# A change to a kernel

A Trainium2 kernel in raw Bass. Each change is traced through the code before it is run; then its result is given, and at the end why.

## The inputs

From the reference program:

~~~python
D_MODEL = 2048
BATCH = 1
SEQ = 256
DEPTH = 1
HEAD_DIM = 128
N_MIX_HEADS = D_MODEL // HEAD_DIM
A_HEADS = N_MIX_HEADS // 4
B_HEADS = (N_MIX_HEADS - A_HEADS) // 2
C_HEADS = N_MIX_HEADS - A_HEADS - B_HEADS
A_DK = HEAD_DIM
A_DV = HEAD_DIM
A_W = A_HEADS * A_DK
B_W = B_HEADS * HEAD_DIM
C_W = C_HEADS * HEAD_DIM
MIX_W = A_W + B_W + C_W
IN_SPLITS = [A_W, A_W, A_W, A_W, B_W, B_W, B_W, B_HEADS, C_W, C_W, C_W]
IN_COLS = sum(IN_SPLITS)
A_CHUNK = 64
B_Q_BLOCK = 128
C_BLOCK = 256
C_TOPK = 3
C_Q_BLOCK = 64
D_FF = 5632
CONV_W = 3
PLE_DIM = 256
EPS = 1e-6
TINY = 1e-30
NEG = -1e30
MIX_WIDTH = D_MODEL
BLOCK = 128
SWA_HEADS = 16
SWA_KV_HEADS = 2
SWA_HEAD_DIM = 64
SWA_GROUP = SWA_HEADS // SWA_KV_HEADS
WINDOW = 128
REL_BUCKETS = 32
REL_MAX_DIST = 128
MLA_HEADS = 8
MLA_Q_RANK = 384
MLA_KV_RANK = 128
MLA_NOPE_DIM = 128
MLA_ROPE_DIM = 64
MLA_V_DIM = 128
MLA_QK_DIM = MLA_NOPE_DIM + MLA_ROPE_DIM
ROPE_THETA = 10000.0
D_FF_2 = 4 * D_MODEL
OFF_SWA_Q = 0
def setup_inputs(seed=0):
    out = dict(first_inputs(seed))
    for name, value in second_inputs(seed + 1).items():
        if name != "x":
            out[name + "_2"] = value
    return out
def setup_inputs(seed=0):
    import zlib
    import numpy as np
    out = dict(_drawn_inputs(seed))
    spreads = {}
    factors = {'attn_norm': 3.946,
     'fox_bf': 4.395,
     'hgrn_onorm': 8.0,
     'fox_qnorm': 8.0,
     'fox_knorm': 8.0,
     'moba_qnorm': 8.0,
     'moba_knorm': 8.0,
     'ffn_norm': 4.233,
     'conv_b': 8.0,
     'ple_norm': 64.0,
     'b_mod_2': 5.096,
     'attn_norm_g_2': 8.0,
     'swa_sinks_2': 200.0,
     'rel_bias_2': 12.301,
     'mla_q_norm_g_2': 31.587,
     'mla_kv_norm_g_2': 38.469,
     'mlp_norm_g_2': 22.836,
     'final_norm_g_2': 21.845}
    for name, (base, spread) in spreads.items():
        noise = np.random.default_rng([zlib.crc32(name.encode()), seed]).standard_normal(out[name].shape)
        drawn = base * np.exp(spread * noise) if base else spread * noise
        out[name] = __import__('jax').numpy.asarray(drawn.astype(out[name].dtype))
    for name, factor in factors.items():
        out[name] = (out[name] * factor).astype(out[name].dtype)
    return out
~~~

## The kernel

This version passes the check below. Parts that the changes do not touch are left out, as marked.

~~~python
from contextlib import ExitStack
import numpy as np
import concourse.bass as bass
from concourse import mybir
F32 = mybir.dt.float32
F32R = mybir.dt.float32r
ACT = mybir.ActivationFunctionType
ALU = mybir.AluOpType
AX = mybir.AxisListType
P = 128
T = 256
DM = 2048
KB = DM // P
EPS = 1e-6
TINY = 1e-30
NEG = -1e30
HD = 128
A_H, B_H, C_H = 4, 6, 6
D_FF = 5632
D_FF2 = 8192
SWA_H, SWA_D, SWA_KV = 16, 64, 2
MLA_H, MLA_N, MLA_R = 8, 128, 64
MLA_QR, MLA_KVR = 384, 128
REL = 32
LVL = [1, 2, 4, 8, 16, 32, 64]
LN_SPLIT = 2.0 ** -40
SLOPES = [float(np.float32(2.0) ** np.float32(-8.0 * (i + 1) / C_H)) for i in range(C_H)]
CH = 8
NC1 = D_FF // (CH * P)
CH_LAST = D_FF // P - CH * NC1
NC2 = D_FF2 // (CH * P)
U_A, U_B, U_C = 16, 19, 18
U_OUT = 8
U_FFN1 = 3 * D_FF // P
# ... lines 35 to 40 stand in the diff
HS = 4
LOOK = 3
NMOD = 2 * 6 * KB
MOD_SLOTS = 2
COLS = {}
_n = 0
for _name, _k in (("attn", 16), ("ffn", 16), ("ple", 16), ("attn2", 16), ("mlp2", 16), ("final", 16),
                  ("fq", 1), ("fk", 1), ("mq", 1), ("mk", 1), ("onorm", 1), ("lb", 4),
                  ("qn", 3), ("kvn", 1), ("bf", 1), ("sink", 16), ("eps", 1), ("bmod", 96), ("conv", 4 * (D_FF // P))):
    COLS[_name] = (_n, _k)
    _n += _k
NPAR = _n
HROWS = 32 + 2 * B_H
def stages(*names):
    return {n: i + 1 for i, n in enumerate(names)}
class Counts:
    def __init__(self, eng, **start):
        self.eng, self.n, self.i, self.per = eng, dict(start), None, {}
    def val(self, name, value):
        step = self.per.get(name, 0)
        return value + self.i * step if step else value
    def loop(self, times, body, **per):
        before = dict(self.n)
        with self.eng.Fori(0, times) as i:
            self.i, self.per = i, per
            body()
        up = {k: self.n[k] - before[k] for k in self.n}
        assert all(up[k] == per.get(k, 0) for k in up), (up, per)
        self.i, self.per = None, {}
        for k in up:
            self.n[k] = before[k] + times * up[k]
H_EXP, H_REC, H_KEY, H_LNIN, H_LN, H_SCAN, H_SIGQ, H_SILUQ = 10, (12, 14), 16, 18, 19, 20, 22, 24
H_V, H_LV, H_STEP, H_GATE = 26, 26, 4, 36
H_END = H_LV + H_STEP * (len(LVL) + 1)
def timed(*events):
    return stages(*[n for _, n in sorted(events, key=lambda e: e[0])])
HA = timed((H_EXP, "exp_nf"), (H_EXP, "lb_exp"), (H_LN, "ln"), (H_SIGQ, "sig_q"), (H_V + 1, "vtok"),
           *[(H_LV + H_STEP * n + 1, f"exp{m}") for n, m in enumerate(LVL + [128])], (H_GATE, "sig_g"),
           (H_END, "at01"), (H_END + 1, "sq"), (H_END + 2, "rms"))
HV = timed((H_EXP, "lb_d"), (H_LNIN, "ln_in"), (H_SCAN, "w_free_q"), (H_SILUQ, "silu_q"),
           *[(H_LV + H_STEP * n + d, f"{w}{m}") for n, m in enumerate(LVL + [128]) for d, w in ((0, "dec"), (1, "kq"))],
           (H_GATE + 1, "silu_g"), (H_END + 2, "rstd"), (H_END + 3, "done"))
HP = timed((H_V, "vT"), *[(H_LV + H_STEP * n, f"lvl{m}") for n, m in enumerate([0] + LVL + [128])],
           (H_END + 1, "o"), (H_END + 2, "var"), (H_END + 3, "rstd"))
def build(nc, a):
    ctx = ExitStack()
    with ctx:
        base = [16512]
        def at(name, shape, off_kb, dt=F32):
            return nc.alloc_sbuf_tensor_at(name, shape, dt, offset=base[0] + int(off_kb * 1024))
        def sem(name):
            return ctx.enter_context(nc.semaphore(name))
        raw = at("raw", [P, RAW, 2048], 0)
        wh = at("wh", [P, HS, 1024], 32, F32R)
        wl = at("wl", [P, HS, 1024], 48, F32R)
        modraw = at("modraw", [P, MOD_SLOTS, 1024], 64)
        cb = at("cb", [P, 2048], 72)
        tbias = at("tbias", [P, SWA_H, T], 112)
# ... lines 99 to 110 left out
        lat = at("lat", [P, 28, T], 148)
# ... lines 112 to 173 left out
        rel_dram = nc.dram_tensor("rel_rows", [SWA_H, 384], F32, kind="Internal").ap()
        c_dram = nc.dram_tensor("c_silu", [KB, P], F32, kind="Internal").ap()
        s_raw = [sem(f"raw_loaded{i}") for i in range(RAW)]
        s_round, s_split, s_used, s_evac = map(sem, ("hi_rounded", "lo_ready", "half_used", "block_taken"))
# ... lines 178 to 216 left out
        for name, nu, nb in (("A", U_A, 16), ("B", U_B, 19), ("C", U_C, 18), ("out", U_OUT, 16), ("outb", U_OUT, 16),
                             ("ffn1", U_FFN1 - KB // 4, 2 * (D_FF // P) + KB * NC1), ("plep", U_PLEP, 8),
                             ("down1", KB // 4, KB), ("pleg", U_PLEG, 16),
                             ("in2", U_IN2, U_IN2), ("uq", U_UQ, 6), ("ukv", U_UKV, 8),
# ... lines 221 to 223 left out
            b0 += nb
# ... lines 225 to 239 left out
            if kind == "eight":
                return [(h, [(t, t) for t in range(8)], True, True)]
            if kind == "quad":
                return [(2 * h + b, [(4 * b + k, k) for k in range(4)], True, True) for b in range(2)]
            raise ValueError(kind)
        NBLK = {"full": 1, "eight": 2, "quad": 4}
        XPAIR = [xs[:, k, :, :] for k in range(KB)]
        XFFN = XPAIR[0:8] + [xc[:, k, :, :] for k in range(8)]
        XP = [px[:, k, :, :] for k in range(2)]
        XD = [xd[:, k, :, :] for k in range(KB)]
        XOF = {"attn": XPAIR, "ffn": XFFN, "ple": XPAIR, "attn2": XD, "mlp2": XD}
        XLAT = [xlat[:, k, :, :] for k in range(4)]
        XMIX = {"out": [xm[:, k, :, :] for k in range(KB // 2)] + XPAIR[8:16], "out2": XPAIR[8:16] + XPAIR[0:8]}
        SCALED = {"B": U_A, "C": U_A + U_B, "out": U_A + U_B + U_C,
                  "pleg": U_A + U_B + U_C + 2 * (D_FF // P)}
        SCALED["in2"] = SCALED["pleg"] + U_PLEG
        SCALED["ffn2"] = SCALED["in2"] + U_IN2
        hpairs = lambda buf, n=CH: [buf[:, j, :, :] for j in range(n)]
        FIRST_BLOCKS, ENTRY_SUMS = 4, (4, 6)
        MOD_UNIT = 5
        JOB_LAG = 3
        LEVELS = LVL + [128]
        FOX_V, FOX_J, MOBA_N = 8, 13, 2 * U_C - 8
        MOBA_V = {30: 0, 34: 1}
        MIX_AT = 29
        MOBA_J = 1
        REL_AT, VT_AT, LAT, SWA_EARLY, SWA_J = 24, 8, 19, 6, 8
        MLA_J = 2
        SQ_EIGHT, SQ_QUAD, SQ_PLE = 5, 3, 10
        SUM_EIGHT, SUM_QUAD, SUM_PLE = (9, 13), (7,), (14, 22, 30)
        def share(n, i, first, end):
            i, m = i - first, end - first
            return range(n * i // m, n * (i + 1) // m) if 0 <= i < m else ()
        normed_in = lambda u: share(KB, u, 3, 14)
        LATE_MODS = 18
        POOL_MODS = NMOD - LATE_MODS
        fox_steps = lambda i: share(B_H + JOB_LAG, i, FOX_J, MOBA_N)
        moba_steps = lambda i: share(C_H + JOB_LAG, i, MOBA_J, 2 * U_OUT - 1)
        SWA_STEP = [SWA_J + 2 * s if s < SWA_EARLY else LAT + 2 + s - SWA_EARLY for s in range(SWA_H + JOB_LAG)]
        swa_steps = lambda i: [s for s, at_half in enumerate(SWA_STEP) if at_half == i]
        mla_steps = lambda i: share(MLA_H + JOB_LAG, i, MLA_J, 2 * U_OUT - 1)
        out_taken = lambda steps, i: [j - JOB_LAG for j in steps(i) if j >= JOB_LAG]
        qt = lambda t: slice(t * P, (t + 1) * P)
        into = lambda j, n: strip[:, 2 * B_H - 1 - j:2 * B_H - 1 - j + n]
        into2 = lambda j: strip2[:, 2 * B_H - 1 - j:2 * B_H - 1 - j + HROWS]
        spread2 = lambda j: pick[:, j:j + 1].to_broadcast([HROWS, P])
        spread = lambda j, n: ident[0:n, j:j + 1].to_broadcast([n, P])
        part = lambda t: slice(P * t, P * (2 * t + 1))
        keys = lambda t: P * (t + 1)
        def fox_job(h):
            sel = ident[0:B_H, h:h + 1]
            return dict(scores=lambda t: [(sec[:, S0 + h, qt(t)], sec[:, S0 + B_H + h, 0:keys(t)]),
                                          (sel.to_broadcast([B_H, P]), fnp[:, 1, 0:keys(t)])],
                        bias=causal, scale=1.0, slope=None, sink=None, row=lambda t: fqt[:, B_H * t + h:B_H * t + h + 1],
                        v=[vt[:, q, h * P:(h + 1) * P] for q in range(2)], rows=slice(0, P), out=mix[:, A_H + h, :])
        def moba_job(h):
            return dict(scores=lambda t: [(sec[:, S1 + h, qt(t)], sec[:, S1 + C_H + h, 0:keys(t)])],
                        bias=dist, scale=None, slope=SLOPES[h], sink=None,
# ... lines 298 to 307 stand in the diff
            r = slice(SWA_D * (h % 2), SWA_D * (h % 2) + SWA_D)
            kv = h % SWA_KV
            return dict(scores=lambda t: [(sec2[r, SWA_Q[h // 2], qt(t)], sec2[r, SWA_K, 0:keys(t)])],
                        bias=tbias[:, h, ::-1], scale=SWA_D ** -0.5, slope=None, sink=col("sink", h),
                        v=[vt[:, 0, q * P + kv * SWA_D:q * P + (kv + 1) * SWA_D] for q in range(2)],
                        rows=r, out=mix[r, h // 2, :])
        def mla_job(h):
            r = slice(MLA_R * (h % 2), MLA_R * (h % 2) + MLA_R)
            return dict(scores=lambda t: [(lat[:, QN + h, qt(t)], lat[:, KN + h, 0:keys(t)]),
                                          (lat[r, QR + h // 2, qt(t)], sec2[r, KR, 0:keys(t)])],
                        bias=causal, scale=(MLA_N + MLA_R) ** -0.5, slope=None, sink=None,
                        v=[vt[:, q, h * P:(h + 1) * P] for q in range(2)], rows=slice(0, P), out=mix[:, 8 + h, :])
        @block.sync
        def _(sp):
            def load_x(g):
                sp.dma_start(x[:, 4 * g:4 * g + 4, :], a["x"][:, 4 * g:4 * g + 4, :]).then_inc(s_x[g], 16)
            sp.dma_start(par[:, :], a["par"]).then_inc(s_par, 16)
            load_x(0)
            sp.dma_start(raw[:, 0, 0:1024], a["w"][0, :, 0:1024]).then_inc(s_w0, 16)
            load_x(1)
            sp.dma_start(raw[:, 0, 1024:2048], a["w"][0, :, 1024:2048]).then_inc(s_raw[0], 16)
            sp.dma_start(raw[:, 1, 0:1024], a["w"][1, :, 0:1024]).then_inc(s_w2, 16)
            sp.dma_start(raw[:, 1, 1024:2048], a["w"][1, :, 1024:2048]).then_inc(s_raw[1], 16)
            load_x(2)
            load_x(3)
            for u in range(2, RAW):
                sp.dma_start(raw[:, u, :], a["w"][u, :, :]).then_inc(s_raw[u], 16)
            for dst, src in ((ident[:, :], a["ident"]), (dist[:, :], a["dist"]), (causal[:, :], a["causal"])):
                sp.dma_start(dst, src).then_inc(s_const, 16)
            sp.dma_start(hmask[:, :, :], a["hmask"]).then_inc(s_hm, 16)
            rounds, rest = divmod(UNITS - RAW, RAW)
            with sp.Fori(0, rounds) as i:
                for r in range(RAW):
                    sp.wait_ge(s_split, i * (2 * RAW) + 2 * r + 2)
                    sp.dma_start(raw[:, r:r + 1, :],
                                 a["w"][bass.ds(i * RAW + (RAW + r), 1), :, :].rearrange("a p n -> p a n")
                                 ).then_inc(s_raw[r], 16)
            for r in range(rest):
                u = RAW * (rounds + 1) + r
                sp.wait_ge(s_split, 2 * (u - RAW) + 2)
                sp.dma_start(raw[:, r, :], a["w"][u, :, :]).then_inc(s_raw[r], 16)
            for q in range(4):
                sp.wait_ge(s_fin, q + 1)
                sp.dma_start(a["out"][:, 4 * q:4 * q + 4, :], y[:, 4 * q:4 * q + 4, :]).then_inc(s_out, 16)
            sp.wait_ge(s_out, 64)
        @block.gpsimd
        def _(pool):
            pool.dma_start(crow[:, :], a["c"]).then_inc(s_c, 16)
            pool.wait_ge(s_raw[1], 16)
            for n in range(MOD_SLOTS):
                pool.dma_start(modraw[:, n, :], a["wmod"][n, :, :]).then_inc(s_modl[n], 16)
            pool.wait_ge(s_crow, 1)
            pool.dma_start(c_dram, crow[:, :]).then_inc(s_cw, 16)
            pool.wait_ge(s_cw, 16)
            pool.dma_start(cb[:, :], bass.AP(tensor=c_dram.tensor, offset=0, ap=[[0, P], [1, KB * P]])).then_inc(s_cb, 16)
            with pool.Fori(0, POOL_MODS // MOD_SLOTS - 1) as i:
                for n in range(MOD_SLOTS):
                    pool.wait_ge(s_modu, i * MOD_SLOTS + n + 1)
# ... lines 366 to 380 left out
            for g in range(4):
                src = bass.AP(tensor=rel_dram.tensor, offset=g * 4 * 384, ap=[[1, P], [384, 4], [1, T]])
                pool.dma_start(tbias[:, 4 * g:4 * g + 4, :], src).then_inc(s_rb, 16)
# ... lines 384 to 389 left out
        def _(pe):
            c = Counts(pe, h=0, b=0, hp=0)
            def unit(kind, src, xwait=None, between=None, joined=False):
                for half in range(2):
# ... lines 394 to 398 left out
                    for bi, tiles, first, last in gemm_blocks(kind, half):
                        if first and b + bi >= 4:
                            pe.wait_ge(s_evac, c.val("b", b + bi - 3))
                        out = PS[(b + bi) % 4]
                        for n, (t, k) in enumerate(tiles):
# ... lines 404 to 407 left out
                            xh, xl, pair = src[k][:, 0, :], src[k][:, 1, :], src[k].rearrange("p a t -> p (a t)")
# ... lines 409 to 426 left out
            def early_sums(n, i, at):
                if i in at:
                    square_sums(n, at.index(i))
# ... lines 430 to 523 left out
            def first_blocks():
                for h in range(2 * FIRST_BLOCKS):
                    q, t = divmod(h, FIRST_BLOCKS)
                    if h in ENTRY_SUMS:
                        g = 2 * ENTRY_SUMS.index(h)
# ... lines 529 to 605 left out
            def eights(name, src, between, n):
                for u in range(U_OUT):
                    unit("eight", src[0:8], XS[name] if u == 0 else None, lambda q: between(2 * u + q))
                for u in range(U_OUT):
                    unit("eight", src[8:16], XS[name] + 8 if u == 0 else None,
                         lambda q: early_sums(n, 2 * u + q, SUM_EIGHT))
            eights("mix", XMIX["out"], moba, N_FFN)
            def down(buf):
                c.n["hp"] += CH
                pe.wait_ge(s_h, c.val("hp", c.n["hp"]))
                for _ in range(KB // 2):
                    unit("eight", hpairs(buf))
            def ups(src, n=CH, name=None, late_sums=None, joined=False):
                for j in range(n):
                    unit("full", src, XS[name] if name and j == 0 else None, joined=joined)
# ... lines 621 to 625 left out
            for _ in range(NC1 - 1):
# ... lines 627 to 633 left out
            for _ in range(2 * U_PLEP):
                hh, b = c.n["h"], c.n["b"]
                pe.wait_ge(s_split, hh + 1)
                for q in range(2):
                    pe.wait_ge(s_evac, b + q - 3)
# ... lines 639 to 641 left out
                            w = slice((4 * q + 2 * r + k) * P, (4 * q + 2 * r + k + 1) * P)
                            hi, lo = wh[:, hh % HS, w], wl[:, hh % HS, w]
                            nc.tensor.matmul(out, hi, XP[k][:, 0, :], start=k == 0, stop=False)
                            nc.tensor.matmul(out, hi, XP[k][:, 1, :], start=False, stop=False)
                            m = nc.tensor.matmul(out, lo, XP[k][:, 0, :], start=False, stop=k == 1)
                m.then_inc(s_used, 1)
                c.n["h"] += 1
                c.n["b"] += 2
            pe.wait_ge(s_h, CH * NC1 + CH_LAST)
            c.n["hp"] += CH_LAST
            for u in range(KB // 4):
                unit("quad", hpairs(hs, CH_LAST), between=lambda q: early_sums(N_PLE, 2 * u + q, SUM_QUAD), joined=True)
            def pleg(i):
                early_sums(N_ATTN2, i, SUM_PLE)
                if i == REL_AT:
                    pe.wait_ge(s_rl, 32)
                    nc.tensor.matmul(PS[5][0:SWA_H, 0:384], relb[:, :], oneh[:, :], start=True, stop=True).then_inc(s_rp, 1)
            for u in range(U_PLEG):
                unit("full", XPAIR, XS["ple"] if u == 0 else None, lambda q: pleg(2 * u + q))
                for g in ((1, 2), (3,))[u] if u < 2 else ():
                    square_sums(N_PLE, g)
            def swa(i):
                if i == 4:
                    square_sums(N_ATTN2, 3)
                if i == VT_AT:
                    pe.wait_ge(s_rr, 1)
                    pe.wait_ge(s_evac, FIRST["in2"][1] + SWA_V + 1)
                    for t in range(2):
                        m = nc.tensor.transpose(PS[7][:, qt(t)], sec2[:, SWA_V, qt(t)], ident[:, :])
                    m.then_inc(s_vT, 1)
                if i == LAT + 1:
                    pe.wait_ge(s_hsq, 13)
                    pe.wait_ge(s_oe, J_SWA + SWA_EARLY - JOB_LAG)
                    for k in range(3):
                        m = nc.tensor.matmul(PS[7][:, 0:T], ones[:, :], hsq4[:, k, :], start=k == 0, stop=k == 2)
                    m.then_inc(s_hss, 1)
                    nc.tensor.matmul(PS[7][:, T:2 * T], ones[:, :], hsq4[:, 3, :], start=True, stop=True).then_inc(s_hss, 1)
                for j in swa_steps(i):
                    if j == JOB_LAG:
                        pe.wait_ge(s_vt, 7)
                    if j == SWA_EARLY:
                        pe.wait_ge(s_hrms, 4)
                    if j % 2 == 0 and j < SWA_H:
                        pe.wait_ge(s_evac, FIRST["in2"][1] + SWA_Q[j // 2] + 1)
                    job_step(J_SWA, swa_job, SWA_H, j)
            pe.wait_ge(s_sh, 2)
            for u in range(U_IN2):
                unit("full", XD, XS["attn2"] if u == 0 else None, lambda q: swa(2 * u + q), True)
            pe.wait_ge(s_cl, 3)
            for n in range(2 * (U_UQ + U_UKV)):
                swa(2 * U_IN2 + n)
                r = n - ROPE_AT
                if 0 <= r < len(ROPE):
                    if r == 0:
                        pe.wait_ge(s_cs, 32)
                        pe.wait_ge(s_lg, J_MLA)
                    if r >= 2:
# ... lines 699 to 709 stand in the diff
                        out = PS[(b + q) % 4][:, r * T:(r + 1) * T]
                        for k, pair in enumerate(src):
                            t = (2 * q + r) * len(src) + k
                            hi, lo = wh[:, hh % HS, t * P:(t + 1) * P], wl[:, hh % HS, t * P:(t + 1) * P]
                            nc.tensor.matmul(out, hi, pair[:, 0, :], start=k == 0, stop=False)
                            nc.tensor.matmul(out, hi, pair[:, 1, :], start=False, stop=False)
                            m = nc.tensor.matmul(out, lo, pair[:, 0, :], start=False, stop=k == len(src) - 1)
                m.then_inc(s_used, 1)
                c.n["h"] += 1
                c.n["b"] += nb
            def mla(i):
                if i == 0:
                    pe.wait_ge(s_evac, FIRST["out2"][1])
                    pe.wait_ge(s_oe, J_MLA)
                if i < MLA_H // 2:
                    v_transposes(7, lat[:, VN:VN + MLA_H, :], i)
                for j in mla_steps(i):
                    if j == 0:
                        pe.wait_ge(s_kvr, len(ROPE))
                    job_step(J_MLA, mla_job, MLA_H, j)
            eights("mix2", XMIX["out2"], mla, N_MLP2)
            pe.wait_ge(s_sh, 4)
            ups(XD, name="mlp2", late_sums=N_MLP2, joined=True)
            ups(XD, joined=True)
            pe.wait_ge(s_xs, XS["mlp2n"] + KB)
            for _ in range(NC2 // 2 - 1):
                for q in range(2):
                    down(hs2[q])
                    ups(XPAIR)
            down(hs2[0])
            c.n["hp"] += CH
            pe.wait_ge(s_h, c.n["hp"])
            def token_sums(src, first, last):
                for t in range(2):
                    m = nc.tensor.matmul(PS[4 + t][:, 0:1], src[:, qt(t)], ones[:, 0:1], start=first, stop=last)
                m.then_inc(s_ssq, 1)
            def final_sums(i):
                if i in SUM_EIGHT:
                    g = SUM_EIGHT.index(i)
                    pe.wait_ge(s_sqs, 4 * N_FINAL + g + 1)
                    token_sums(sqs[:, g, :], g == 0, False)
            for u in range(KB // 2):
                unit("eight", hpairs(hs2[1]), between=lambda q: final_sums(2 * u + q))
            assert c.n["h"] == 2 * UNITS and c.n["b"] == FIRST["end"][1]
            pe.wait_ge(s_sqs, 4 * N_FINAL + 3)
            token_sums(sqs[:, 2, :], False, False)
            for k in range(4):
                pe.wait_ge(s_lsq, k + 1)
                token_sums(sq[:, 1, k, :], False, k == 3)
            pe.wait_ge(s_rcol, 1)
            for t in range(2):
                m = nc.tensor.matmul(PS[6][:, qt(t)], rcol[:, t:t + 1].to_broadcast([P, P]), ident[:, :], start=True, stop=True)
            m.then_inc(s_rrow, 1)
        @block.scalar
        def _(act):
            c = Counts(act, h=0, b=0, t=0, g=0, y=0, k=0)
            def rnd(h):
                if h < 2 * UNITS:
                    u = h // 2
                    if h == 0:
                        act.wait_ge(s_w0, 16)
                    elif h == 2:
                        act.wait_ge(s_w2, 16)
                    elif h in (1, 3):
                        act.wait_ge(s_raw[u], 16)
                    elif h % 2 == 0:
                        v = 16 * (u // RAW + 1)
                        act.wait_ge(s_raw[u % RAW], v + c.i * (c.per["h"] * 16 // (2 * RAW)) if c.per else v)
                    if h >= HS:
                        act.wait_ge(s_used, c.val("h", h - HS + 1))
                    nc.scalar.activation(wh[:, h % HS, :], raw[:, u % RAW, (h % 2) * 1024:(h % 2 + 1) * 1024],
                                         ACT.Copy).then_inc(s_round, 1)
            def step(after=None, between=None, first=None, late=None):
                for q in range(2):
                    if first and q == 0:
                        first()
                    rnd(c.n["h"] + LOOK)
                    c.n["h"] += 1
                    if after and q == 0:
                        after()
                    if late and q == 1:
                        late()
                    if between:
                        between(q)
            def half_copy(tmps):
                n = c.n["t"]
                act.wait_ge(s_used, c.val("h", c.n["h"]))
                slots = tmps.shape[1]
                if n >= slots:
                    act.wait_ge(s_scl, c.val("t", n - slots + 1))
                nc.scalar.activation(tmps[:, n % slots, :], PS[c.n["b"] % 4][:, T:2 * T], ACT.Copy).then_inc(s_hc, 1)
                c.n["t"] += 1
                c.n["b"] += 1
            low_half = lambda: half_copy(tk)
            low_half_a = lambda: half_copy(tk_a)
            def steps(n):
                for _ in range(n):
                    step()
            def latent_take(n):
                b, q = FIRST["uq"][1] + sum(LATENT_BANKS[:n]), LATENT_BANKS[n] - 1
                act.wait_ge(s_used, c.n["h"])
                act.wait_ge(s_evac, b)
                nc.scalar.activation(LATENT_DST[n][q], PS[(b + q) % 4][:, :], ACT.Copy).then_inc(s_evac, 1)
            def squares(n, g):
                if 4 * n + g >= 2:
                    act.wait_ge(s_sqs, 4 * n + g - 1)
                nc.scalar.activation(sq[:, g % 2, :, :], x[:, 4 * g:4 * g + 4, :], ACT.Square).then_inc(s_sq, 1)
            def early_squares(n, i, first, every, ready):
                g, r = divmod(i - first, every)
                if r == 0 and 0 <= g < 3:
                    ready(g)
                    squares(n, g)
            def root_table():
                nc.scalar.activation(small[:, 36:37], col("eps"), ACT.Sqrt)
            def root(n):
                act.wait_ge(s_ssq, 4 * n + 4)
                nc.scalar.activation(RSTD[n][:, 0:T], PS[4][:, 0:T], ACT.Sqrt, scale=1.0 / DM, bias=col("eps")).then_inc(s_rms, 1)
            def hi_x(name, ks):
                for k in ks:
                    nc.scalar.activation(XOF[name][k][:, 0, 0:T], x[:, k, :], ACT.Copy, scale=GAIN[name][:, k:k + 1]
                                         ).then_inc(s_yh, 1)
            def shift_hi(n, shift):
                act.wait_ge(s_mod, n + 1)
                nc.scalar.activation(xd[:, :, 0, T:T + 2], shift.unsqueeze(2).to_broadcast([P, KB, 2]), ACT.Copy
                                     ).then_inc(s_sh, 1)
            def hi_normed(ks):
                for k in ks:
                    act.wait_ge(s_yn, k + 1)
                    nc.scalar.activation(xs[:, k, 0, :], yn[:, k % 4, :], ACT.Identity, bias=SH2[:, k:k + 1]
                                         ).then_inc(s_yh, 1)
            def his(phase, dsts, srcs):
                act.wait_ge(s_used, 2 * FIRST[phase][0])
                for d, s in zip(dsts, srcs):
                    nc.scalar.activation(d[:, 0, :], s, ACT.Copy).then_inc(s_yh, 1)
            def add_bias(phase, j, dst, fn=ACT.Identity):
                act.wait_ge(s_scl, SCALED[phase] + j + 1)
                nc.scalar.activation(dst, tb[:, j % 2, 0:T], fn, bias=tb[:, j % 2, T:T + 1]).then_inc(s_evac, 1)
            def head_norm(m, s0, i):
                if 0 <= i < 3:
                    for j in (2 * i, 2 * i + 1):
                        if j >= 2:
                            act.wait_ge(s_hss, 6 * m + j - 1)
                        nc.scalar.activation(hsq[:, j % 2, :], sec[:, s0 + 2 * j:s0 + 2 * j + 2, :]
                                             .rearrange("p a t -> p (a t)"), ACT.Square).then_inc(s_hsq, 1)
                if i == 3:
                    act.wait_ge(s_hss, 6 * m + 6)
                    nc.scalar.activation(hrs[:, :], PS[6][0:HROWS, 0:T], ACT.Sqrt, scale=1.0 / HD,
                                         bias=col("eps")[0:HROWS, :]).then_inc(s_hrms, 1)
            def v_copy(n, g, bank=None):
                act.wait_ge(s_vT, n + g + 1)
                nc.scalar.activation(vt[:, :, 2 * g * P:(2 * g + 2) * P],
                                     PS[6 + g % 2 if bank is None else bank][:, :].rearrange("p (t c) -> p t c", t=2), ACT.Copy).then_inc(s_vt, 1)
            def job_step(j0, make, n, j):
                if 0 <= j - 3 < n:
                    d, J = make(j - 3), j0 + j - 3
                    act.wait_ge(s_pv, J + 1)
                    nc.scalar.activation(d["out"], PS[7][d["rows"], 0:T], ACT.Copy).then_inc(s_oe, 1)
                if 0 <= j - 2 < n:
                    J = j0 + j - 2
                    act.wait_ge(s_tr, J + 1)
                    if J >= 2:
                        act.wait_ge(s_pv, J - 1)
                    nc.scalar.activation(probT[:, J % 2, :], PS[6][:, 0:3 * P], ACT.Copy).then_inc(s_pt, 1)
# ... lines 873 to 995 left out
            def eights(phase, jobs_done, between, n, into_next, mixed, begin=None):
# ... lines 997 to 1000 left out
                def second(i):
                    if i:
                        act.wait_ge(s_evac, b + i)
                        hi_x(into_next, [i - 1])
                    early_squares(n, i, SQ_EIGHT, 4, lambda g: act.wait_ge(s_evac, b + 4 * g + 4))
# ... lines 1006 to 1010 left out
                act.wait_ge(s_evac, b + KB)
# ... lines 1012 to 1057 left out
            for _ in range(NC1 - 1):
# ... lines 1059 to 1066 left out
            def proj_take(n):
                act.wait_ge(s_used, c.n["h"])
                act.wait_ge(s_evac, FIRST["plep"][1] + 2 * n)
                for q in range(2):
                    nc.scalar.activation(mix[:, 4 * n + 2 * q:4 * n + 2 * q + 2, :].rearrange("p a t -> p (a t)"),
                                         PS[(FIRST["plep"][1] + 2 * n + q) % 4][:, :], ACT.Copy).then_inc(s_evac, 1)
# ... lines 1073 to 1082 left out
            def last_down(i):
                if i:
                    act.wait_ge(s_evac, b + 2 * i)
                    hi_x("ple", (2 * i - 2, 2 * i - 1))
                early_squares(N_PLE, i, SQ_QUAD, 2, lambda g: act.wait_ge(s_evac, b + 4 * g + 4))
            for u in range(KB // 4):
                step(between=lambda q: last_down(2 * u + q))
            act.wait_ge(s_evac, b + KB)
# ... lines 1091 to 1118 left out
            def swa(i):
# ... lines 1120 to 1122 left out
                if i == LAT - 1:
                    act.wait_ge(s_evac, FIRST["in2"][1] + CKV + 1)
# ... lines 1125 to 1130 left out
                for k in (0, 1, 2) if i == LAT + 5 else (3,) if i == LAT + 6 else ():
                    act.wait_ge(s_qk, 2 + k // 3)
                    nc.scalar.activation(XLAT[k][:, 0, :], sec2[:, CQ + k, :], ACT.Copy).then_inc(s_ch, 1)
# ... lines 1134 to 1142 left out
            for n in range(len(LATENT_BANKS)):
# ... lines 1144 to 1150 left out
            latent_take(len(LATENT_BANKS) - 1)
# ... lines 1152 to 1166 left out
            def relu2(n):
# ... lines 1168 to 1171 left out
                act.wait_ge(s_evac, FIRST["ffn2"][1] + n + 1)
# ... lines 1173 to 1184 left out
            for _ in range(NC2 // 2 - 2):
                ffn2_body(lambda: h_hi(hs2[1], CH - 1))
            downs2(lambda: h_hi(hs2[1], CH - 1))
            def weighted(k):
                act.wait_ge(s_evac, FIRST["end"][1] - KB + k + 1)
# ... lines 1190 to 1194 left out
            def final(i):
                if i:
                    weighted(i - 1)
                early_squares(N_FINAL, i, SQ_EIGHT, 4, lambda g: act.wait_ge(s_evac, FIRST["end"][1] - KB + 4 * g + 4))
# ... lines 1199 to 1208 left out
        def _(dve):
# ... lines 1210 to 1236 left out
            def take(dst):
                nc.vector.tensor_reduce(dst, bank()[:, :].rearrange("p (a t) -> p t a", a=2), AX.X, ALU.add
                                        ).then_inc(s_evac, 1)
            def take_scaled(dst, tmps, by):
# ... lines 1241 to 1243 left out
                nc.vector.tensor_tensor(tmp, bank()[:, 0:T], tmp, ALU.add).then_inc(s_evac, 1)
                dve.wait_ge(s_evac, c.val("b", c.n["b"]))
# ... lines 1246 to 1250 left out
            def add_joined(ks):
                for k in ks:
                    nc.vector.tensor_tensor(x[:, k, :], bank()[:, 0:T], x[:, k, :], ALU.add).then_inc(s_evac, 1)
                dve.wait_ge(s_evac, c.n["b"])
            def add_blocks(ks, gate=None):
                bs = [bank() for _ in ks]
                for q in range(2):
# ... lines 1258 to 1266 left out
                    else:
                        for i in ins:
                            i.then_inc(s_evac, 1)
# ... lines 1270 to 1310 left out
            def take_rstd(phase, j, by):
                if j >= 2:
                    dve.wait_ge(s_evac, FIRST[phase][1] + j - 1)
                nc.vector.tensor_tensor(tb[:, j % 2, :], bank()[:, 0:T + 2], by[:, :], ALU.mult).then_inc(s_scl, 1)
            def lo(ready, pair, src, shift=None):
                dve.wait_ge(s_yh, ready + 1)
                hi = pair[:, 0, :].bitcast(F32)
                if shift is None:
                    m = nc.vector.tensor_tensor(pair[:, 1, :], src, hi, ALU.subtract)
                else:
                    m = nc.vector.scalar_tensor_tensor(pair[:, 1, :], src, shift, hi, ALU.add, ALU.subtract)
# ... lines 1322 to 1420 left out
            def decays(k):
# ... lines 1422 to 1431 left out
                mask = hmask[:, 0 if prev == 0 else 1 + LVL.index(prev), :].unsqueeze(1).to_broadcast([P, A_H, P])
# ... lines 1433 to 1445 left out
            def hgrn(i):
# ... lines 1447 to 1456 left out
                if i in H_REC:
                    n = 2 * H_REC.index(i)
# ... lines 1459 to 1633 left out
            for _ in range(NC1 - 1):
# ... lines 1635 to 1644 left out
            dve.wait_ge(s_evac, FIRST["down1"][1])
# ... lines 1646 to 1699 left out
            def swa(i):
# ... lines 1701 to 1706 left out
                for k in range(2):
# ... lines 1708 to 1717 left out
                    if i == LAT + 6 + k:
                        for j in (3,) if k else range(3):
                            dve.wait_ge(s_ch, j + 1)
                            nc.vector.tensor_tensor(XLAT[j][:, 1, :], sec2[:, CQ + j, :], XLAT[j][:, 0, :].bitcast(F32),
# ... lines 1722 to 1734 left out
            def latent_take(n):
                if LATENT_BANKS[n] == 2:
                    b = FIRST["uq"][1] + sum(LATENT_BANKS[:n])
                    dve.wait_ge(s_evac, b)
                    nc.vector.tensor_copy(LATENT_DST[n][0], PS[b % 4][:, :]).then_inc(s_evac, 1)
# ... lines 1740 to 1750 left out
            for n in range(len(LATENT_BANKS)):
                half((lambda: latent_take(n - 1)) if n else None, after=lambda: (swa(2 * U_IN2 + n), rope(n - ROPE_AT)),
                     pre=lambda: swa_jobs(2 * U_IN2 + n))
                c.n["b"] += LATENT_BANKS[n]
            tail(lambda: latent_take(len(LATENT_BANKS) - 1))
# ... lines 1756 to 1764 left out
            dve.wait_ge(s_evac, FIRST["out2"][1])
            eights("out2", J_END, mla, mla_jobs, N_MLP2, "mlp2", G1, lambda: shift_lo(1, SH2))
            def relu2(j):
# ... lines 1768 to 1770 left out
                dve.wait_ge(s_evac, c.val("b", c.n["b"]))
# ... lines 1772 to 1804 left out
            for _ in range(NC2 // 2 - 2):
# ... lines 1806 to 1816 left out
_OUT = "out_0_dram"
def kernel(**inputs):
    import concourse.bacc as bacc
    from concourse.bass_utils import run_bass_kernel_spmd as run
    i = {k: np.asarray(v) for k, v in inputs.items()}
    f32 = np.float32
    def feature_major(m):
        return np.ascontiguousarray(m.T.reshape(-1, P, m.shape[0]).transpose(1, 0, 2))
    def tiles(m):
        k, n = m.shape
        return m.reshape(k // P, P, n // P, P).transpose(2, 1, 0, 3)
    w = np.zeros((UNITS, P, 2, 8, P), f32)
    at = [0]
    def put(t, per_half):
        b, _, k, _ = t.shape
        if per_half == 0:
            w[at[0]:at[0] + b] = t.reshape(b, P, 2, 8, P)
            at[0] += b
        else:
            t = t.reshape(b // (2 * per_half), 2, per_half, P, k, P).transpose(0, 3, 1, 2, 4, 5)
            n = t.shape[0]
            w[at[0]:at[0] + n, :, :, 0:per_half * k] = t.reshape(n, P, 2, per_half * k, P)
            at[0] += n
    def row_halves_apart(n):
        t = w[0:n].transpose(2, 0, 1, 3, 4).copy()
        w[0:n] = t.reshape(n, 2, P, 8, P).transpose(0, 2, 1, 3, 4)
    w_in = i["w_in"][0]
    a_w, b_w, c_w = A_H * HD, B_H * HD, C_H * HD
    o = 4 * a_w + 3 * b_w
    put(tiles(w_in[:, a_w:2 * a_w]), 0)
    row_halves_apart(A_H)
    put(tiles(w_in[:, 0:a_w]), 0)
    put(tiles(w_in[:, 2 * a_w:o]), 0)
    put(tiles(w_in[:, o:o + P]), 0)
    put(tiles(w_in[:, o + B_H:o + B_H + 3 * c_w]), 0)
    for k in (0, KB // 2):
        put(tiles(i["w_out"][0])[:, :, k:k + KB // 2, :], 1)
    gate, up, down = (i[k][0] for k in ("w_gate", "w_up", "w_down"))
    n = CH * P
    for c in range(NC1 + 1):
        put(tiles(gate[:, c * n:(c + 1) * n]), 0)
        if c:
            put(tiles(down[(c - 1) * n:c * n, :]), 1)
        put(tiles(up[:, c * n:(c + 1) * n]), 0)
    put(tiles(i["w_ple_proj"][0]), 4)
    put(tiles(down[NC1 * n:, :]), 2)
    put(tiles(i["w_ple_gate"][0]), 0)
    w2 = i["w_in_2"][0]
    q, kv = SWA_H * SWA_D, SWA_D
    kr = q + 2 * SWA_KV * kv + MLA_QR + MLA_KVR
    lat = q + 2 * SWA_KV * kv
    order = [g * (SWA_H // SWA_KV) + j for j in range(SWA_H // SWA_KV) for g in range(SWA_KV)]
    swa_cols = np.concatenate([np.arange(h * SWA_D, (h + 1) * SWA_D) for h in order])
    w2q = w2[:, swa_cols]
    put(tiles(np.concatenate([w2[:, q + SWA_KV * kv:lat], w2[:, q:q + SWA_KV * kv], w2q[:, 0:3 * P], w2[:, lat:kr],
                              w2q[:, 3 * P:q], w2[:, kr:], w2[:, kr:]], axis=1)), 0)
    uq = i["w_uq_2"][0].reshape(MLA_QR, MLA_H, MLA_N + MLA_R)
# ... lines 1874 to 1879 stand in the diff
    ff1, ff2 = i["w_ff1_2"][0], i["w_ff2_2"][0]
    for c in range(NC2 + 2):
        if c >= 2:
            put(tiles(ff2[(c - 2) * n:(c - 1) * n, :]), 1)
        if c < NC2:
            put(tiles(ff1[:, c * n:(c + 1) * n]), 0)
    assert at[0] == UNITS
    par = np.zeros((P, NPAR), f32)
    def param(name, v):
        o, k = COLS[name]
        par[:, o:o + k] = v.reshape(k, P).T
    for name, key in (("attn", "attn_norm"), ("ffn", "ffn_norm"), ("ple", "ple_norm"), ("attn2", "attn_norm_g_2"),
                      ("mlp2", "mlp_norm_g_2"), ("final", "final_norm_g_2"), ("fq", "fox_qnorm"), ("fk", "fox_knorm"),
                      ("mq", "moba_qnorm"), ("mk", "moba_knorm"), ("onorm", "hgrn_onorm"), ("lb", "lb_logits"),
                      ("qn", "mla_q_norm_g_2"), ("kvn", "mla_kv_norm_g_2"), ("bmod", "b_mod_2")):
        param(name, i[key])
    par[0:B_H, COLS["bf"][0]] = i["fox_bf"][0]
    par[:, COLS["eps"][0]] = EPS
    par[:, COLS["sink"][0]:COLS["sink"][0] + SWA_H] = i["swa_sinks_2"].reshape(-1)[order]
    taps = np.concatenate([i["conv_w"][0], i["conv_b"]], axis=0).reshape(4, -1, P)
    par[:, COLS["conv"][0]:] = taps.transpose(2, 1, 0).reshape(P, -1)
    p_, j_ = np.arange(P)[:, None], np.arange(T)[None, :]
    seen = j_ <= P + p_
    dist = np.where(seen, -(P + p_ - j_), -1e33).astype(f32)
    causal = np.where(seen, 0.0, NEG).astype(f32)
    s_, t_ = np.arange(P)[:, None], np.arange(P)[None, :]
    hmask = np.stack([s_ == t_] + [(s_ // (2 * m) == t_ // (2 * m)) & (s_ // m % 2 == 0) & (t_ // m % 2 == 1)
                                   for m in LVL], axis=1).astype(f32)
    d = 2 * P - 1 - np.arange(3 * P)
    ok = (d >= 0) & (d < P)
    nf = np.maximum(d, 1).astype(f32)
    far = REL // 2 + (np.log(nf / f32(REL // 2)) / f32(np.log(P / (REL // 2))) * f32(REL // 2)).astype(np.int32)
    bucket = np.where(ok, np.where(d < REL // 2, d, np.minimum(far, REL - 1)), REL)
    oneh = (np.arange(REL + 1)[:, None] == bucket[None, :]).astype(f32)
    rel = np.concatenate([i["rel_bias_2"][:, order], np.full((1, SWA_H), NEG, f32)], axis=0)
    half = MLA_R // 2
    freq = f32(10000.0) ** (-np.arange(half, dtype=f32) / f32(half))
    ang = (np.arange(T, dtype=f32)[None, :] * freq[:, None])[np.arange(P) % half]
    sign = np.where(np.arange(P) % MLA_R < half, -1.0, 1.0).astype(f32)[:, None]
    cossin = np.stack([np.cos(ang), sign * np.sin(ang)], axis=1).astype(f32)
    swap = np.where(np.arange(P) % MLA_R < half, np.arange(P) + half, np.arange(P) - half)
    perm = (np.arange(P)[:, None] == swap[None, :]).astype(f32)
    arrays = {
        "w": w.reshape(UNITS, P, 2048),
        "wmod": np.ascontiguousarray(i["w_mod_2"][0].T).reshape(6 * KB, P, 2, 1024).transpose(0, 2, 1, 3).reshape(NMOD, P, 1024),
        "x": feature_major(i["x"][0]), "p": feature_major(i["p"][0, 0]),
        "c": i["c_2"].reshape(KB, P),
        "par": par, "ident": np.eye(P, dtype=f32), "dist": dist, "causal": causal, "hmask": hmask,
        "rel": rel, "oneh": np.concatenate([oneh[:, 382::-1], oneh[:, 383:]], axis=1), "cossin": cossin, "perm": perm,
    }
    nc = bacc.Bacc("TRN2", target_bir_lowering=False, num_devices=1)
    aps = {}
    for name, v in arrays.items():
        arrays[name] = v = np.ascontiguousarray(v)
        aps[name] = nc.dram_tensor(f"in_{name}", v.shape, mybir.dt.from_np(v.dtype), kind="ExternalInput").ap()
    aps["out"] = nc.dram_tensor(_OUT, (P, KB, T), F32, kind="ExternalOutput").ap()
    build(nc, aps)
    r = run(nc, [{f"in_{k}": v for k, v in arrays.items()}], core_ids=[0])
    got = r.results[0][_OUT]
    return got.transpose(2, 1, 0).reshape(1, T, DM)
~~~

## The check

Each version is built for the chip and then run in the instruction-level simulator with its race detector on. The run must end, and the outputs must be finite and agree with the reference within bounds. A version can fail by a data race, a semaphore race, a deadlock, NaN or inf, wrong values, a read of memory that it has not written, or a refusal by the build. The simulator fills memory that was never written with NaN and refuses most reads of bytes that still belong to an earlier tile.

## Change 1, to the kernel above

~~~diff
--- before.py
+++ after.py
@@ -35,6 +35,7 @@
 U_PLEP, U_PLEG = 2, 16
 U_IN2 = 15
 U_UQ, U_UKV = 3, 2
+KEY_HALVES = (0, 0, 1, 0, 1, 0, 1, 0, 1, 0)
 U_FFN2 = 2 * D_FF2 // P
 UNITS = U_A + U_B + U_C + 2 * U_OUT + U_FFN1 + U_PLEP + U_PLEG + U_IN2 + U_UQ + U_UKV + 2 * U_OUT + U_FFN2
 RAW = 4
@@ -298,10 +299,11 @@
                         v=[vt[:, q, h * P:(h + 1) * P] for q in range(2)], rows=slice(0, P), out=mix[:, A_H + B_H + h, :])
         SWA_V, SWA_K, SWA_Q, CQ, CKV, KR = 0, 1, (2, 3, 4, 9, 10, 11, 12, 13), 5, 8, 14
         QN, QR, KN, VN = 0, 8, 12, 20
-        LATENT_BANKS = [1] * (2 * U_UQ) + [2] * (2 * U_UKV)
-        _dst = [lat[:, o + q:o + q + 2, :].rearrange("p a t -> p (a t)")
-                for o, n in ((QR, 4), (QN, 8), (VN, 8), (KN, 8)) for q in range(0, n, 2)]
-        LATENT_DST = [_dst[sum(LATENT_BANKS[:n]):sum(LATENT_BANKS[:n + 1])] for n in range(len(LATENT_BANKS))]
+        LATENT_BANKS = [2 if key else 1 for key in KEY_HALVES]
+        FIRST_KEY = KEY_HALVES.index(1)
+        _dst = [iter([lat[:, o + q:o + q + 2, :].rearrange("p a t -> p (a t)") for o, n in parts for q in range(0, n, 2)])
+                for parts in (((QR, 4), (QN, 8)), ((VN, 8), (KN, 8)))]
+        LATENT_DST = [[next(_dst[key]) for _ in range(1 + key)] for key in KEY_HALVES]
         ROPE = [sec2[:, KR, :]] + [lat[:, QR + q, :] for q in range(4)]
         ROPE_AT = 2
         def swa_job(h):
@@ -699,11 +701,11 @@
                         pe.wait_ge(s_kvr, r - 1)
                     pe.wait_ge(s_evac, FIRST["uq"][1] + (r + 1) // 2)
                     nc.tensor.matmul(PS[4 + r % 2][:, 0:T], perm[:, :], ROPE[r], start=True, stop=True).then_inc(s_pm, 1)
-                if n == 2 * U_UQ:
+                if n == FIRST_KEY:
                     pe.wait_ge(s_cl, 4)
                 hh, b, nb = c.n["h"], c.n["b"], LATENT_BANKS[n]
                 pe.wait_ge(s_split, hh + 1)
-                src = XLAT[0:3] if n < 2 * U_UQ else XLAT[3:4]
+                src = XLAT[3:4] if KEY_HALVES[n] else XLAT[0:3]
                 for q in range(nb):
                     pe.wait_ge(s_evac, b - 3 if nb == 1 else b - 2)
                     for r in range(2):
@@ -1874,6 +1876,11 @@
     put(tiles(np.concatenate([uq[:, :, MLA_N:].reshape(MLA_QR, -1), uq[:, :, :MLA_N].reshape(MLA_QR, -1)], axis=1)), 2)
     ukv = i["w_ukv_2"][0].reshape(MLA_KVR, MLA_H, MLA_N + HD)
     put(tiles(np.concatenate([ukv[:, :, MLA_N:].reshape(MLA_KVR, -1), ukv[:, :, :MLA_N].reshape(MLA_KVR, -1)], axis=1)), 4)
+    first = at[0] - U_UQ - U_UKV
+    halves = w[first:at[0]].transpose(0, 2, 1, 3, 4).reshape(-1, P, 8, P).copy()
+    turn = [iter(range(0, 2 * U_UQ)), iter(range(2 * U_UQ, 2 * (U_UQ + U_UKV)))]
+    for h, key in enumerate(KEY_HALVES):
+        w[first + h // 2, :, h % 2] = halves[next(turn[key])]
     w_out2 = np.concatenate([i["w_out_2"][0][swa_cols], i["w_out_2"][0][q:]], axis=0)
     for k in (0, KB // 2):
         put(tiles(w_out2)[:, :, k:k + KB // 2, :], 1)
~~~

### Trace

1. The hunks, in diff order.
   - `KEY_HALVES = (0, 0, 1, 0, 1, 0, 1, 0, 1, 0)` is added, ordering the ten latent halves.
   - `LATENT_BANKS`, `FIRST_KEY`, `_dst` and `LATENT_DST` are rebuilt. They set the PSUM bank count per half and the destinations in `lat`, and the takes on `s_evac` follow them.
   - On the PE, the wait `s_cl >= 4` moves from n=6 to `FIRST_KEY`, and `src` is picked by key.
   - On the host, the ten halves of the five latent units in `w` are permuted.

2. Counts. The zeros stand at n = 0, 1, 3, 5, 7, 9, six of them, which is 2*U_UQ. The ones stand at 2, 4, 6, 8, four of them, which is 2*U_UKV. `LATENT_BANKS` is [1,1,2,1,2,1,2,1,2,1], sum 14, as 6 + 8 gave before, so the block offsets of later phases keep their values.

3. Destinations. The key-0 iterator yields QR 2 pairs and QN 4 pairs: n=0 takes QR+0..1, n=1 takes QR+2..3, and n=3, 5, 7, 9 take QN. The key-1 iterator yields VN 4 pairs and then KN 4 pairs: n=2 and n=4 take VN, n=6 and n=8 take KN. Six and eight items are drawn, so neither iterator runs out.

4. Host weights. `w[first:at[0]]` has shape (5, P, 2, 8, P). After the transpose and reshape it is (10, P, 8, P), copied. Iterator 0 gives old halves 0..5 and iterator 1 gives 6..9. Each write `w[first + h // 2, :, h % 2]` is (P, 8, P). Half n=2 receives old half 6, the first ukv half (V columns), matching VN. Half n=9 receives old half 5, the last QN pair. Values and order agree.

5. Does the earlier key half read `XLAT[3]` too soon, or hang? The low part is written on DVE at `i == LAT + 6 + k` with k=1, which is i=26. The first key half is i = 30 + 2 = 32. `pe.wait_ge(s_cl, 4)` now stands before n=2. The producing steps come at least six halves earlier in DVE's and ACT's programs, so the wait is both present and satisfiable.

6. Rope. With `ROPE_AT = 2`, r = n-2. The wait is `FIRST["uq"][1] + (r + 1) // 2`: r=1 and 2 need one take, r=3 and 4 need two. Takes 0 and 1 are single ACT takes in order, and block 2 cannot be taken before offset value 2 since both takers wait for it. These waits still name the QR data they need.

7. The block offsets relative to `FIRST["uq"][1]` are now: n0: 0; n1: 1; n2: 2,3; n3: 4; n4: 5,6; n5: 7; n6: 8,9; n7: 10; n8: 11,12; n9: 13. Before, the pairs began at 6, 8, 10, 12.

8. Who takes a pair? DVE has `dve.wait_ge(s_evac, b)` and then `tensor_copy(LATENT_DST[n][0], PS[b % 4])` with +1. ACT has `act.wait_ge(s_evac, b)` and then the Copy from `PS[(b + q) % 4]`, q=1, with +1. Both wait for the same start value b, so the two increments that bring `s_evac` from b to b+2 are unordered. The value b+1 does not tell which bank is free. Each engine runs its own stream and meets the other only through semaphores, as the Trainium skill's big-picture page states.

9. What does the PE wait for? `pe.wait_ge(s_evac, b - 3 if nb == 1 else b - 2)`. In the old order, pairs at 6, 8, 10, 12 waited for 4, 6, 8, 10. The first two values follow single takes and the last two stand at the end of a whole pair, so no value fell inside a pair.

10. New order by hand.
    - n3, b=4, single, waits 1: one ordered take, fine.
    - n4, b=5, pair, waits 3. It writes banks 5%4=1 and 6%4=2 (up to the common base), last used by blocks 1 and 2. Takes 0 and 1 give 2. The third increment is DVE's take of block 2 or ACT's take of block 3.
    - If ACT is first, 3 is reached with block 2 still unread, and the PE starts matmuls with `start=k == 0` into its bank.
    - n5, b=7, single, waits 4: the full pair, fine.
    - n6, b=8, pair, waits 6, inside pair 5,6, and block 9 reuses block 5's bank. The ambiguity repeats.
    - n8, b=11, waits 9, inside pair 8,9, and block 12 reuses block 8's bank.
    - n9, b=13, waits 10: fine.

11. Does another wait close n4? `pe.wait_ge(s_split, hh + 1)` concerns the low half of this weight. ACT rounds ahead by `LOOK = 3` halves into four slots, while DVE calls `latent_take(n - 1)` in half n, so take 2 belongs to DVE's half 3. The body of `half` is left out, so the exact split position is unseen, but a split running ahead with that rounding precedes take 2. The rope wait at n4 is `s_kvr >= 1`, for r=0, whose DVE call is in half 2, before take 2. `s_cl >= 4` was met at n2. The `s_used` waits on ACT and DVE order their reads after the PE's writes, not the reverse. No printed line orders the PE's n4 write after DVE's read of block 2.

12. The hazard itself: a TensorE write and a VectorE read in one bank. The Trainium skill's PSUM page says two engines on the same bank and quadrant at once raise a collision and asks for guarding by bank. Here the guard is a count either of two increments can meet.

13. Do early V writes disturb the sliding-window jobs? `SWA_STEP` ends at 21 + 12 = 33, i.e. n=3, while `lat[:, VN...]` is now written by take 2 around that half. `lat` spans 148 to 176 KB, and `tbias` at 112 to 128 is clear of it. The other allocations are left out, so this stays undecided and carries little weight.

14. Next phase: out2 block 14 would wait 11 and block 15 would wait 12, the latter inside pair 11,12. `mla(0)` waits for `FIRST["out2"][1]`, i.e. 14. Its place inside `unit` is left out, so this is not counted.

15. Weighing. Layout, destinations, ropes and `s_cl` hold. The fault is at n=4, and again at n=6 and n=8: `s_evac >= b-2` now falls in the middle of a pair whose two increments come unordered from ACT and DVE. The ambiguous wait is met before the bank overwrite it would permit, so the forecast is a semaphore race, with a data race on the PSUM bank as the nearest alternative.

Verdict before the run: it fails with a semaphore race (chance of passing: 10 in 100).

### Result

The version failed with a semaphore race.

~~~text
SemaphoreRace: PE (I-9733) waits for semaphore $107 block_taken >= 311, which can be met by Activation (I-18062) (incremented it to 311) and also by DVE (I-23429) (incremented it to 312): on hardware the wait may pass after either.
~~~

## Trying a fix

Step 10 names it: the block counts put `FIRST["uq"][1]` at 308, so 311 is half n=4's `b - 2`, met inside the Activation and DVE takes of blocks 310 and 311. The wait must name that pair's end, `b - 1`; this also mends n=6 and n=8.

~~~diff
--- before.py
+++ after.py
@@ -708,5 +708,5 @@
                 src = XLAT[3:4] if KEY_HALVES[n] else XLAT[0:3]
                 for q in range(nb):
-                    pe.wait_ge(s_evac, b - 3 if nb == 1 else b - 2)
+                    pe.wait_ge(s_evac, b - 3 if nb == 1 else b - 1)
                     for r in range(2):
                         out = PS[(b + q) % 4][:, r * T:(r + 1) * T]
~~~

Pairs now wait for 309, 312, 315 and 318: 309 follows one ordered take, the others a whole pair. Single halves keep sound values. Each wait names takes from at least two halves earlier, a lag the old order had, so a deadlock is unlikely. Block 323 of the next phase waits inside a pair, but `mla(0)` likely waits for 322 before it. The early VN writes could still meet a left-out buffer or reader. Chance of passing: 77 in 100.

The patched version passed the check.

The run confirms that the new order of the ten latent halves holds with `b - 1`; the patched version was not run on a chip. The patch cures the fault. It asks for more order than before: half n=2 waits for one take more than its banks need, and the first block of each later pair also waits for the whole earlier pair. The forecast's word on `mla(0)` rests on left-out lines of `unit`, and the two takers still start unordered.

## Why change 1 failed

Where each take adds 1, a wait for a count names the takes before it only if every increment that it does not count is ordered after the wait, or after the increments that it counts, unless an earlier wait already covers them. Two engines may raise one semaphore under that rule. Here the takes of blocks 310 and 311 are ordered neither way, so 311 may mean either of them, as the message reports. Before the change the pairs stood last, and their thresholds were reached after single takes or at a pair's end.

A chip can be harmed: the later block reuses the bank of a block that DVE may not have read, and no printed line holds PE back. That outcome was not run.

The trace in hindsight. The deciding steps 8 to 10 hold. The repeats at halves 6 and 8 (counts 314 and 317) follow from the same arithmetic and were not reported; the patched version moves those waits too. Step 11 rested partly on the left-out body of `half`. Step 14's wait for offset 12 still falls inside a pair in the patched version; the pass fits the wait in `mla(0)` coming first, which likely orders it. Step 13's doubt about early V writes is settled for the simulator only, since the patched version keeps the new half order.

To carry over. When halves drained by two engines are reordered under one counting semaphore, recompute each waiter's threshold and check that none falls between two increments that nothing orders against each other, as when their makers wait only for the same start count, unless an earlier wait already covers both.
